# A change to a kernel

A Trainium2 kernel in raw Bass. Each change is traced through the code before it is run; then its result is given, and at the end why.

## The inputs

From the reference program:

~~~python
D_MODEL = 1024
BATCH = 1
SEQ = 512
DEPTH = 1
DEC_BATCH = 8
DEC_SEQ = 4
PAST_LEN = 4096
PAGE_SIZE = 128
MIX_WIDTH = D_MODEL
POOL_WIDTH = MIX_WIDTH // 2
POOL_WINDOWS = (2, 4, 8, 16)
POOL_GROUPS = len(POOL_WINDOWS)
POOL_GROUP_DIM = POOL_WIDTH // POOL_GROUPS
POOL_BUF = max(POOL_WINDOWS) - 1
SGU_WIDTH = MIX_WIDTH - POOL_WIDTH
SGU_HEADS = 4
SGU_HEAD_DIM = SGU_WIDTH // SGU_HEADS
CHUNK = 128
IN_WIDTH = POOL_WIDTH + 2 * SGU_WIDTH
N_EXPERTS = 32
TOP_K = 4
D_FF = D_MODEL
SWIGLU_LIMIT = 7.0
SWIGLU_ALPHA = 1.702
MOE_BLOCK = 128
PLE_DIM = 256
RMS_EPS = 1e-6
LN_EPS = 1e-5
kernel_name = "hybrid_pool_sgu_moe_decoder_step"
_drawn_inputs = setup_inputs
def setup_inputs(seed: int = 0) -> dict:
    key = jax.random.key(seed)
    ks = jax.random.split(key, 32)
    f32 = jnp.float32
    nrm = lambda k, shape, scale: jax.random.normal(k, shape, f32) * scale
    return {
        "x_prompt": nrm(ks[0], (BATCH, SEQ, D_MODEL), 1.0),
        "x_sample": nrm(ks[1], (DEC_BATCH, DEC_SEQ, D_MODEL), 1.0),
        "state_pool": nrm(ks[2], (DEPTH, DEC_BATCH, POOL_BUF, POOL_WIDTH), 1.0),
        "p_prompt": nrm(ks[3], (DEPTH, BATCH, SEQ, PLE_DIM), 1.0),
        "p_sample": nrm(ks[4], (DEPTH, DEC_BATCH, DEC_SEQ, PLE_DIM), 1.0),
        "norm_mix": 1.0 + nrm(ks[5], (DEPTH, D_MODEL), 0.01),
        "w_in": nrm(ks[6], (DEPTH, D_MODEL, IN_WIDTH), D_MODEL ** -0.5),
        "w_pool": nrm(ks[7], (DEPTH, POOL_GROUPS, POOL_GROUP_DIM, POOL_GROUP_DIM), POOL_GROUP_DIM ** -0.5),
        "pool_scale": 1.0 + nrm(ks[8], (DEPTH, POOL_GROUPS, POOL_GROUP_DIM), 0.1),
        "sgu_ln_g": 1.0 + nrm(ks[9], (DEPTH, SGU_HEADS, SGU_HEAD_DIM), 0.01),
        "sgu_ln_b": nrm(ks[10], (DEPTH, SGU_HEADS, SGU_HEAD_DIM), 0.01),
        "sgu_w": nrm(ks[11], (DEPTH, SGU_HEADS, CHUNK, CHUNK), CHUNK ** -0.5),
        "sgu_b": 1.0 + nrm(ks[12], (DEPTH, SGU_HEADS, CHUNK), 0.1),
        "w_out": nrm(ks[13], (DEPTH, MIX_WIDTH, D_MODEL), MIX_WIDTH ** -0.5),
        "norm_ffn": 1.0 + nrm(ks[14], (DEPTH, D_MODEL), 0.01),
        "w_router": nrm(ks[15], (DEPTH, D_MODEL, N_EXPERTS), D_MODEL ** -0.5),
        "b_router": nrm(ks[16], (DEPTH, N_EXPERTS), 0.01),
        "w_up": nrm(ks[17], (DEPTH, N_EXPERTS, D_MODEL, 2 * D_FF), D_MODEL ** -0.5),
        "b_up": nrm(ks[18], (DEPTH, N_EXPERTS, 2 * D_FF), 0.01),
        "w_down": nrm(ks[19], (DEPTH, N_EXPERTS, D_FF, D_MODEL), D_FF ** -0.5),
        "b_down": nrm(ks[20], (DEPTH, N_EXPERTS, D_MODEL), 0.01),
        "w_ple_gate": nrm(ks[21], (DEPTH, D_MODEL, D_MODEL), D_MODEL ** -0.5),
        "w_ple_proj": nrm(ks[22], (DEPTH, PLE_DIM, D_MODEL), PLE_DIM ** -0.5),
        "norm_final": 1.0 + nrm(ks[23], (D_MODEL,), 0.01),
    }
def setup_inputs(seed=0):
    import zlib
    import numpy as np
    out = dict(_drawn_inputs(seed))
    spreads = {}
    factors = {'sgu_ln_g': 19.588,
     'sgu_ln_b': 65.024,
     'b_up': 8.0,
     'b_down': 59.875,
     'norm_final': 194.799,
     'norm_mix': 2.748,
     'norm_ffn': 10.959,
     'b_router': 8.0}
    for name, (base, spread) in spreads.items():
        noise = np.random.default_rng([zlib.crc32(name.encode()), seed]).standard_normal(out[name].shape)
        drawn = base * np.exp(spread * noise) if base else spread * noise
        out[name] = __import__('jax').numpy.asarray(drawn.astype(out[name].dtype))
    for name, factor in factors.items():
        out[name] = (out[name] * factor).astype(out[name].dtype)
    return out
~~~

## The kernel

This version passes the check below. Parts that the changes do not touch are left out, as marked.

~~~python
from contextlib import ExitStack
import concourse.bass as bass
from concourse import mybir
F32 = mybir.dt.float32
F32R = mybir.dt.float32r
I32 = mybir.dt.int32
U32 = mybir.dt.uint32
ALU = mybir.AluOpType
ACT = mybir.ActivationFunctionType
AX = mybir.AxisListType
P = 128
RING = 6
SPLIT = 3
UP_CHUNKS = 8
DN_CHUNKS = 4
STEP_CHUNKS = UP_CHUNKS + DN_CHUNKS
FIRST_GATHER = 7
NO_ROW = 4096
def build(nc, x_prompt, x_sample, state_pool, p_prompt, p_sample, norm_mix, w_in, w_pool, pool_scale,
# ... lines 20 to 23 left out
    DB, DS = x_sample.shape[:2]
    NS = DB * DS
    T = SEQ + NS
    TT = SEQ // P + 1
    LAST = TT - 1
    NT = [P] * LAST + [NS]
# ... lines 30 to 34 left out
    KD = D // P
    IN = w_in.shape[2]
    SG = (IN - PW) // 2
    E = w_router.shape[2]
# ... lines 39 to 46 left out
    EXT = LEAD + SEQ + DB * SB
# ... lines 48 to 54 left out
    with ctx:
        def sb(name, shape, dt=F32, scope=ctx):
            return scope.enter_context(nc.sbuf_tensor(name, shape, dt))
        def sem(name):
            return ctx.enter_context(nc.semaphore(name))
# ... lines 60 to 135 left out
        with ExitStack() as s:
# ... lines 137 to 151 left out
            h2T = sb("h2T", [P, KD, P], scope=s)
# ... lines 153 to 207 left out
            before = sb("before", [P, P], scope=s)
# ... lines 209 to 222 left out
            over = sb("over", [P, E], scope=s)
# ... lines 224 to 266 left out
        ps = ctx.enter_context(nc.psum_tensor("ps", [P, 8, 512], F32))
# ... lines 268 to 286 left out
        h2_banks = ps[:, 4:6, :]
# ... lines 288 to 313 left out
        ld = {n: sem("ld_" + n) for n in (
            "gain w_v w_v2 w_z w_u small pool_w state sgu ln w_out gain2 router bias ple p gain_f w_out2 w_out3".split())}
# ... lines 316 to 338 left out
        s_route = sem("routing_ready")
# ... lines 340 to 342 left out
        s_out = sem("outputs_stored")
        ring = [sem(f"raw_landed_{i}") for i in range(RING)]
        s_hi = sem("chunk_hi")
        s_lo = sem("chunk_lo")
        s_hused = sem("chunk_hi_used")
        s_lused = sem("chunk_lo_used")
        s_mixlo = sem("mix_low_parts")
        s_gated = sem("gated_products")
        s_woh = sem("w_out_high_parts")
        s_wol = sem("w_out_low_parts")
        s_outa = sem("last_tile_half_summed")
# ... lines 354 to 359 stand in the diff
        s_lgd = sem("logits_scaled")
        s_rkp = sem("ranks_summed")
        s_rkd = sem("ranks_read")
        s_cntp = sem("counts_summed")
        s_cntd = sem("counts_read")
        s_pTp = sem("p_transposed")
        s_pTd = sem("pT_copied")
        s_slp = sem("slots_summed")
        s_sld = sem("slots_read")
        s_ple0p = sem("first_embedding_done")
        s_ple0d = sem("first_embedding_copied")
# ... lines 371 to 397 left out
        s_y = sem("y_rows_ready")
# ... lines 399 to 452 left out
        def _(sp):
# ... lines 454 to 478 left out
            load(w_router_sb[:], w_router[0].rearrange("(k p) e -> p k e", p=P), "router")
            load(b_router_sb[:], b_router[0].partition_broadcast(P), "router")
# ... lines 481 to 501 left out
            def load_up(J, s, e, c):
                raw_free(J, s)
                sp.dma_start(raw[:, slot(s), :], up_dram[bass.ds(e * UP_CHUNKS + c, 1), :, :].rearrange(
# ... lines 505 to 510 left out
            def step(J, e_up, e_dn):
                for c in range(UP_CHUNKS):
                    load_up(J, UP_CHUNKS + c, e_up, c)
                for c in range(DN_CHUNKS):
                    load_dn(J, 2 * UP_CHUNKS + c, e_dn, c)
# ... lines 516 to 528 left out
            for c in range(4, UP_CHUNKS):
# ... lines 530 to 532 left out
            with sp.Fori(0, E - 1) as J:
                step(J, J + 1, J)
            sp.wait_ge(s_route, 1)
            n_over = sp.value_load(over_i[0:1, 0:1], min_val=0, max_val=OVER)
            with sp.If(n_over > 0):
                with sp.Fori(0, OVER) as b:
                    with sp.If(b < n_over):
                        e_up = sp.value_load(block_expert_i[0:1, bass.ds(b + E, 1)], min_val=0, max_val=E - 1)
                        e_dn = sp.value_load(block_expert_i[0:1, bass.ds(b + (E - 1), 1)], min_val=0, max_val=E - 1)
                        step(b + (E - 1), e_up, e_dn)
            e_dn = sp.value_load(block_expert_i[0:1, bass.ds(n_over + (E - 1), 1)], min_val=0, max_val=E - 1)
            for c in range(DN_CHUNKS):
                load_dn(n_over + (E - 1), UP_CHUNKS + c, e_dn, c)
# ... lines 546 to 574 left out
        def _(pool):
            chain = [0]
            def link(ins):
                chain[0] += 1
                ins.then_inc(s_pchain, 1)
# ... lines 580 to 583 left out
            pool.affine_select(out=ident[:], in_=ident[:], compare_op=ALU.not_equal, fill=1.0, base=0,
# ... lines 585 to 590 left out
            pool.affine_select(out=sgu_w_sb[:], in_=sgu_w_sb[:], compare_op=ALU.is_ge, fill=0.0, base=0,
                               pattern=[[0, G], [-1, P]], channel_multiplier=1).then_inc(s_wpart, 1)
            link(pool.memset(same_seq[:], 1.0))
            link(pool.affine_select(out=same_seq[:], in_=same_seq[:], compare_op=ALU.is_ge, fill=0.0, base=0,
                                    pattern=[[-DS, DB], [0, DS]], channel_multiplier=1))
            pool.affine_select(out=same_seq[:], in_=same_seq[:], compare_op=ALU.is_ge, fill=0.0, base=DS - 1,
# ... lines 597 to 599 left out
            link(pool.iota(pos_iota[:], pattern=[[1, LEAD]], base=1, channel_multiplier=0,
# ... lines 601 to 605 left out
            pool.affine_select(out=before[:], in_=before[:], compare_op=ALU.is_gt, fill=0.0, base=0,
                               pattern=[[1, P]], channel_multiplier=-1).then_inc(s_const, 1)
            pool.iota(expert_iota[:], pattern=[[1, E]], base=0, channel_multiplier=0,
                      allow_small_or_imprecise_dtypes=True).then_inc(s_const, 1)
            pool.iota(slot_iota[:], pattern=[[1, P]], base=0, channel_multiplier=0,
                      allow_small_or_imprecise_dtypes=True).then_inc(s_const, 1)
            pool.iota(block_iota[:], pattern=[[1, NBLK]], base=0, channel_multiplier=0,
                      allow_small_or_imprecise_dtypes=True).then_inc(s_const, 1)
            link(pool.iota(row_code[:], pattern=[[TOPK * P, TT], [1, TOPK]], base=-NO_ROW, channel_multiplier=TOPK,
# ... lines 615 to 617 left out
            link(pool.iota(bias_row[:], pattern=[[0, 1]], base=0, channel_multiplier=1,
# ... lines 619 to 628 left out
            for g in range(G):
# ... lines 630 to 635 left out
                for i in range(g + 1):
# ... lines 637 to 639 left out
                    ins = pool.tensor_tensor(dst[:, lo:EXT], src[:, lo:EXT], src[:, lo - sh:EXT - sh], ALU.add)
                    if i < g:
                        link(ins)
                    else:
                        ins.then_inc(s_sum, 1)
# ... lines 645 to 657 left out
            last_token = pool.to_reg(T - 1)
            last_row = pool.to_reg(T * TOPK - 1)
            def gather(u, col):
                used = u if isinstance(u, int) else pool.to_reg(u)
                pool.wait_ge(s_xzero, 1)
                if not (isinstance(u, int) and u == 0):
                    pool.wait_ge(s_xtp, used)
                for t in range(TT):
                    pool.wait_ge(s_xrow[t], 16)
                pool.indirect_dma_start(x_rows[:], None, xn_dram[:, :], bass.IndirectOffsetOnAxis(ap=col, axis=0),
                                        bounds_check=last_token, oob_is_err=False).then_inc(s_gather, 16)
            def scatter(u):
                ready = u + 1 if isinstance(u, int) else pool.to_reg(u + 1)
                pool.wait_ge(s_route, 1)
                pool.wait_ge(s_stage, ready)
                pool.wait_ge(s_y, ready)
                pool.indirect_dma_start(y4_dram[:, :], bass.IndirectOffsetOnAxis(ap=scatter_col[:, 0:1], axis=0),
                                        y_rows[:], None,
                                        bounds_check=last_row, oob_is_err=False).then_inc(s_scat, 16)
            def step(J):
                pool.wait_ge(s_stage, J if isinstance(J, int) else pool.to_reg(J))
                gather(J + 2, gather_col[:, 0:1])
                scatter(J - 1)
            pool.wait_ge(s_code, 1)
            gather(0, token_of[:, 0:1])
            gather(1, token_of[:, 1:2])
            gather(2, token_of[:, 2:3])
            step(1)
            pool.wait_ge(s_route, 1)
            n_over = pool.value_load(over_i[0:1, 0:1], min_val=0, max_val=OVER)
            with pool.Fori(2, E - 1) as J:
                step(J)
            with pool.If(n_over > 0):
                with pool.Fori(0, OVER) as b:
                    with pool.If(b < n_over):
                        step(b + (E - 1))
# ... lines 694 to 699 left out
        def _(act):
# ... lines 701 to 708 left out
            def x_high(t):
                job_filled(act, ("xT", t))
                act.activation(xTh[:, :, t * P:t * P + NT[t]],
                               banks(("xT", t)).rearrange("p a (b n) -> p (a b) n", n=P)[:, :, 0:NT[t]],
                               ACT.Copy).then_inc(s_xh, 1)
            def w_v_high(i):
                act.wait_ge(ld[("w_v", "w_v2")[i]], 16)
                act.activation(w_v_hi[:, w_z_halves[i], :], w_v_sb[:, w_z_halves[i], :], ACT.Copy).then_inc(s_wvh, 1)
# ... lines 717 to 734 left out
            for i, ks in enumerate(w_z_halves):
                act.activation(w_z_hi[i][:], w_z_sb[:, ks, :], ACT.Copy).then_inc(s_wzh, 1)
# ... lines 737 to 739 left out
            act.activation(w_u_hi[:], w_u_sb[:], ACT.Copy).then_inc(s_wuh, 1)
            act.wait_ge(s_ext0, 2)
            act.wait_ge(s_emptied["V"], EMPTIED[("misc", 0)])
            for g in range(G):
# ... lines 744 to 746 left out
                act.activation(ext[:, g, LEAD:LEAD + HT], bank(name)[:, 0:HT], ACT.Copy)
                act.activation(ext[:, g, LEAD + HT:LEAD + SEQ], bank(name, 1)[:, 0:SEQ - HT], ACT.Copy)
                act.activation(new_cols[:, g, :], new, ACT.Copy)
                act.activation(ext[:, g, LEAD + SEQ:].rearrange("p (b s) -> p b s", b=DB)[:, :, LEAD:],
                               new.rearrange("p (b s) -> p b s", b=DB), ACT.Copy).then_inc(s_emptied["A"], 1)
            job_filled(act, ("newpool", 0))
            act.activation(pool_rows[0:PB, :], bank(("newpool", 0))[0:PB, :], ACT.Copy).then_inc(s_achain, 1)
            act.activation(pool_rows_s[0:NS, :], bank(("newpool", 0), 1)[0:NS, :], ACT.Copy).then_inc(s_emptied["A"], 1)
# ... lines 755 to 759 left out
            for g in range(G):
                name = ("u", g)
                if g == LASTG:
                    act.wait_ge(ld["w_out"], 16)
                    act.wait_ge(s_pout, 16 * POOL_STORES)
                    act.activation(w_out_hi0[:], w_out_a[:, 0], ACT.Copy).then_inc(s_woh, 1)
                    act.activation(w_out_hi1[:], w_out_a[:, 1], ACT.Copy).then_inc(s_woh, 1)
# ... lines 767 to 771 left out
            act.activation(w_out_hi23[:], w_out_a[:, 2:4], ACT.Copy).then_inc(s_woh, 1)
# ... lines 773 to 778 left out
            for i in range(2):
                act.wait_ge(ld[("w_out2", "w_out3")[i]], 16)
                act.activation(w_out_hi_b[:, 2 * i:2 * i + 2], w_out_b[:, 2 * i:2 * i + 2], ACT.Copy).then_inc(s_woh, 1)
            def square2(t):
                act.wait_ge(s_outd, t + 1)
                act.wait_ge(s_sq, TT + t)
                act.activation(junk2[:], resid[:, t, :], ACT.Square, accum_out=sq2[:, t:t + 1]).then_inc(s_sq, 1)
            def bias_high():
                act.wait_ge(ld["bias"], 80)
                act.activation(bias_hl[0:2 * E, 0:2 * FF], bias_raw[0:2 * E, 0:2 * FF], ACT.Copy)
                act.activation(bias_hl[0:3 * E, 2 * FF:], bias_raw[0:3 * E, 2 * FF:], ACT.Copy).then_inc(s_bias_hi, 1)
            def exponentials(t):
                act.wait_ge(s_top, t + 1)
                act.activation(exps[:, t, :], top8[:, t, 0:TOPK], ACT.Exp, bias=neg_max[:, t:t + 1],
                               accum_out=exp_sum[:, t:t + 1]).then_inc(s_exp, 1)
# ... lines 794 to 803 stand in the diff
            act.wait_ge(s_pTp, 1)
            act.activation(pT[:, :, 0:SEQ], ps[:, 0:KP, :], ACT.Copy).then_inc(s_pTd, 1)
            act.wait_ge(s_pTp, 2)
            act.activation(pT[:, :, SEQ:T], ps[:, 3, 0:KP * NS].rearrange("p (k n) -> p k n", n=NS), ACT.Copy).then_inc(s_pTd, 1)
            def hi_part(J, s):
                wait_landed(act, J, s)
                wait_split_used(act, s_hused, J, s)
                if not (isinstance(J, int) and STEP_CHUNKS * J + s < SPLIT):
                    wait_lo(act, J, s - SPLIT)
                act.activation(w_hi[:, s % SPLIT, :], raw[:, slot(s), :], ACT.Copy).then_inc(s_hi, 1)
            exponentials(LAST)
# ... lines 815 to 817 left out
            act.wait_ge(s_lgp, TT)
# ... lines 819 to 822 left out
            act.activation(ple0[:], ple_banks.rearrange("p a n -> p (a n)"), ACT.Copy).then_inc(s_ple0d, 1)
            def xT_high(u):
                act.wait_ge(s_xtp, u + 1)
                act.activation(xT_hi[:].rearrange("p k n -> p (k n)"), tp, ACT.Copy).then_inc(s_xhi, 1)
            def aT_high(u):
                act.wait_ge(s_atp, u + 1)
                act.activation(aT_hi[:].rearrange("p k n -> p (k n)"), tp, ACT.Copy).then_inc(s_ahi, 1)
# ... lines 830 to 832 left out
            def y_out(u, chunks):
# ... lines 834 to 836 left out
                act.activation(y_rows[:], dn, ACT.Copy).then_inc(s_y, 1)
            def step(J, first=False):
                for x in range(STEP_CHUNKS):
                    hi_part(J, UP_CHUNKS + x)
                    if x == 0 and first:
                        swish(0)
                    if x == 1 and first:
                        act.wait_ge(s_gTp, 1)
                        act.activation(gatesT[:], gates_banks.rearrange("p a n -> p (a n)")[:, 0:T], ACT.Copy).then_inc(s_gthi, 1)
                    if x == 2 and not first:
                        y_out(J - 1, STEP_CHUNKS * J + UP_CHUNKS)
                    if x == 4:
                        aT_high(J)
                xT_high(J + 2)
                swish(J + 1)
            xT_high(0)
            for s in range(3, UP_CHUNKS):
                hi_part(0, s)
            act.wait_ge(s_lused, UP_CHUNKS)
            xT_high(1)
            step(0, first=True)
            step(1)
            act.wait_ge(s_route, 1)
            n_over = act.value_load(over_i[0:1, 0:1], min_val=0, max_val=OVER)
            with act.Fori(2, E - 1) as J:
                step(J)
            with act.If(n_over > 0):
                with act.Fori(0, OVER) as b:
                    with act.If(b < n_over):
                        step(b + (E - 1))
            J = n_over + (E - 1)
            def gate_high(c):
                wait_landed(act, J, STEP_CHUNKS + c)
                act.activation(gate_hi[c][:].rearrange("p j n -> p (j n)"), raw[:, slot(c), :], ACT.Copy).then_inc(s_ghi, 1)
            hi_part(J, UP_CHUNKS)
            hi_part(J, UP_CHUNKS + 1)
            act.wait_ge(s_lused, J * STEP_CHUNKS + UP_CHUNKS)
            aT_high(J)
            y_out(n_over + (E - 2), J * STEP_CHUNKS + UP_CHUNKS)
            hi_part(J, UP_CHUNKS + 2)
            hi_part(J, UP_CHUNKS + 3)
            act.wait_ge(s_act, n_over + E)
            act.wait_ge(s_xlo, n_over + (E + 1))
            def ple_out(t):
# ... lines 881 to 883 left out
                act.activation(ple[t][0:NT[t]], pair(PLE_BANK[t])[0:NT[t]].rearrange("p a n -> p (a n)"),
                               ACT.Copy).then_inc(s_ple, 1)
# ... lines 886 to 894 left out
            def x2_high(i):
# ... lines 896 to 899 left out
                act.activation(x2T_hi[:, i % 2, :, 0:n],
                               x2_bank(i).rearrange("p a (b n) -> p (a b) n", n=P)[:, :, 0:n], ACT.Copy).then_inc(s_x2h, 1)
# ... lines 902 to 918 left out
            act.activation(gate[0:NS, 0, :], gate_bank(0)[NS:2 * NS].rearrange("p a n -> p (a n)"), ACT.Copy).then_inc(s_glow, 1)
# ... lines 920 to 935 left out
            act.activation(out_rows[:, LAST % 2, 512:], out_rows[:, LAST % 2, 512:], ACT.Copy,
                           scale=rstd3[:, LAST:LAST + 1]).then_inc(s_orow_b, 1)
        @block.tensor
        def _(pe):
# ... lines 940 to 1052 left out
            pe.wait_ge(ld["router"], 32)
            pe.wait_ge(s_const, 11)
            def out_part(i, ks, part):
                n = NT[i]
                first = part == 0 and ks[0] == 0
                last = part == 2 and ks[-1] == KD - 1
                if first:
# ... lines 1060 to 1063 left out
                    else:
                        pe.wait_ge(s_outd, i - 1)
# ... lines 1066 to 1076 left out
                for b in range(2):
                    for k in ks:
                        cols = slice(i * P, i * P + n)
                        if part == 1:
                            rows_k = mix_low(k)[:, cols]
                        else:
                            rows_k = ext_hi[:, k, LEAD + i * P:LEAD + i * P + n] if k < G else uT_hi[:, k - G, cols]
                        w = w_out_lo(k) if part == 2 else w_out_hi(k)
                        mm = pe.matmul(out_banks(i)[0:n, b, :], rows_k, w[:, b * 512:(b + 1) * 512], start=(first and k == 0),
                                       stop=(last and k == KD - 1), skip_group_check=True)
                if last:
                    mm.then_inc(s_outp, 1)
# ... lines 1089 to 1100 stand in the diff
                if t == 0:
                    pe.wait_ge(s_emptied["A"], EMPTIED[("u", LASTG)])
                else:
                    pe.wait_ge(s_lgd, t)
                pe.wait_ge(s_h2d, t + 1)
                pe.wait_ge(s_wr, 1)
                for k in range(KD):
                    mm = pe.matmul(logits_bank[:, 0:E], h2T[:, k, :], w_router_sb[:, k, :], start=(k == 0), stop=(k == KD - 1))
                mm.then_inc(s_lgp, 1)
            def ranks(t):
                n = NT[t]
                if t > 0:
                    pe.wait_ge(s_rkd, t)
                    pe.wait_ge(s_mask, t)
                for i in range(t):
                    pe.matmul(rank_bank[:, 0:E], ones_r[:], mask[:, i, :], start=(i == 0), stop=False)
                pe.wait_ge(s_mask, t + 1)
                pe.matmul(rank_bank[:, 0:E], before_r[0:n, :], mask[0:n, t, :], start=(t == 0), stop=True).then_inc(s_rkp, 1)
            def slots(t):
                if t == 0:
                    pe.wait_ge(s_outd, TT)
# ... lines 1122 to 1130 left out
                    for i in range(2):
                        out_part(i, ks, part)
            for part in range(3):
                out_part(0, halves[1], part)
            out_part(1, halves[1], 0)
            h2_transposes(0)
            out_part(1, halves[1], 1)
            router(0)
            out_part(1, halves[1], 2)
            for i in range(2, TT):
# ... lines 1141 to 1154 stand in the diff
                for k in range(KP):
                    mm = pe.transpose(ps[:, k, t * P:(t + 1) * P], p_sb[:, t, k * P:(k + 1) * P], ident[:])
            mm.then_inc(s_pTp, 1)
            h2_transposes(LAST)
            for k in range(KP):
                mm = pe.transpose(ps[:, 3, k * NS:(k + 1) * NS], p_sb[0:NS, LAST, k * P:(k + 1) * P], ident[0:NS, 0:NS])
            mm.then_inc(s_pTp, 1)
            def embedding(out, t, bs=(0, 1)):
                pe.wait_ge(ld["ple"], 16)
                for b in bs:
# ... lines 1165 to 1170 left out
            router(LAST)
# ... lines 1172 to 1174 left out
            ranks(LAST)
            pe.wait_ge(s_lgd, TT)
            for t in range(TT):
                mm = pe.matmul(count_cols, ones_r[0:NT[t], :], mask[0:NT[t], t, :], start=(t == 0), stop=(t == LAST))
            mm.then_inc(s_cntp, 1)
            slots(LAST)
            def gates_transposes():
                pe.wait_ge(s_gates, 1)
                pe.wait_ge(s_ple0d, 1)
                for t in range(TT):
                    mm = pe.transpose(gates_banks[:, t // 4, (t % 4) * P:(t % 4) * P + NT[t]],
# ... lines 1186 to 1192 stand in the diff
                        mm = pe.matmul(over_sum, (over_picks_a, over_picks_b)[k // 2][:, k % 2, t, :], over_rows[:, t, k, :],
                                       start=(k == 0 and t == 0), stop=(k == TOPK - 1 and t == LAST))
                mm.then_inc(s_overps, 1)
            def x_transposes(u):
                pe.wait_ge(s_gather, 16 * u + 16)
                if not (isinstance(u, int) and u <= 1):
                    pe.wait_ge(s_alo, u - 1)
                elif u == 1:
                    pe.wait_ge(s_xlo, 1)
                for k in range(KD):
                    mm = pe.transpose(tp[:, k * P:(k + 1) * P], x_rows[:, k * P:(k + 1) * P], ident[:])
                mm.then_inc(s_xtp, 1)
# ... lines 1205 to 1210 left out
            def hi_products(J, s, out, parts, fresh=False, late_low=0):
                wait_hi(pe, J, s)
                for xs in (0, 1):
                    if xs == 1 and late_low:
                        pe.wait_ge(s_xlo, late_low)
                    for xh, xl, base, width in parts:
                        for c in range(0, width, 512):
                            mm = pe.matmul(out[:, c:c + 512], (xh, xl)[xs], w_hi[:, s % SPLIT, base + c:base + c + 512],
                                           start=(fresh and xs == 0 and base == 0), stop=False, skip_group_check=True)
                mm.then_inc(s_hused, 1)
            def lo_products(J, s, out, parts, last):
                wait_lo(pe, J, s)
                for k, (xh, xl, base, width) in enumerate(parts):
                    for c in range(0, width, 512):
                        mm = pe.matmul(out[:, c:c + 512], xh, w_lo[:, s % SPLIT, base + c:base + c + 512],
# ... lines 1226 to 1246 left out
            def up_lo(J, s, c):
                lo_products(J, s, *up_args(c), c == UP_CHUNKS - 1)
# ... lines 1249 to 1252 left out
            def dn_start(u):
                pe.wait_ge(s_ahi, u + 1)
                pe.wait_ge(s_alo, u + 1)
                if not (isinstance(u, int) and u == 0):
                    pe.wait_ge(s_y, u)
            def step(J, first=False, over=False):
                up_start(J + 1, late_low=first)
                for c in range(UP_CHUNKS):
                    up_hi(J, UP_CHUNKS + c, c, late_low=J + 2 if first and c == 0 else 0)
                    if c > 0:
                        up_lo(J, UP_CHUNKS + c - 1, c - 1)
                    elif not first:
                        dn_lo(J, UP_CHUNKS - 1, DN_CHUNKS - 1)
                    if c == 1:
                        a_transposes(J)
                    if c == 5 and over:
                        over_slots()
                for c in range(DN_CHUNKS):
                    if c == 0:
                        if first:
                            pe.wait_ge(s_gTd, 1)
                        if over:
                            pe.wait_ge(s_overd, 1)
                        dn_start(J)
                    dn_hi(J, 2 * UP_CHUNKS + c, c)
                    if c > 0:
                        dn_lo(J, 2 * UP_CHUNKS + c - 1, c - 1)
                    else:
                        up_lo(J, 2 * UP_CHUNKS - 1, UP_CHUNKS - 1)
                        x_transposes(J + 2)
            pe.wait_ge(s_bias, 2)
            pe.wait_ge(s_bzero, 2)
            pe.wait_ge(s_sld, 1)
            up_bias(0, 0)
            up_bias(0, 1)
            embedding(ple_banks, 0, bs=(1,)).then_inc(s_ple0p, 1)
            pe.wait_ge(s_cntd, 1)
            x_transposes(0)
            pe.wait_ge(s_xhi, 1)
            for c in range(UP_CHUNKS):
# ... lines 1293 to 1307 stand in the diff
                    with pe.If(b < n_over):
                        step(b + (E - 1))
            J = n_over + (E - 1)
            a_transposes(J)
            dn_lo(J, UP_CHUNKS - 1, DN_CHUNKS - 1)
            def b_down_sum(j):
                t = BORD[j]
                if j > 0:
                    pe.wait_ge(s_bd, j if BD_BANK[j] == 2 else j - 1)
                for b in range(2):
                    mm = pe.matmul(pair(BD_BANK[j])[0:NT[t], b, :], gatesT[:, t * P:t * P + NT[t]],
# ... lines 1319 to 1327 left out
            for c in range(DN_CHUNKS):
                dn_hi(J, UP_CHUNKS + c, c)
                if c > 0:
                    dn_lo(J, UP_CHUNKS + c - 1, c - 1)
            dn_lo(J, UP_CHUNKS + DN_CHUNKS - 1, DN_CHUNKS - 1)
# ... lines 1333 to 1389 left out
        def _(dve):
            chain = [0]
            def link(ins):
                chain[0] += 1
                ins.then_inc(s_chain, 1)
# ... lines 1395 to 1407 left out
            def x_low(t):
                dve.wait_ge(s_xh, t + 1)
                cols = slice(t * P, t * P + NT[t])
                ins = dve.tensor_tensor(xTl[:, :, cols], banks(("xT", t)).rearrange("p a (b n) -> p (a b) n", n=P)[:, :, 0:NT[t]],
                                        xTh[:, :, cols].bitcast(F32), ALU.subtract)
                ins.then_inc(s_emptied["V"], 1)
# ... lines 1414 to 1427 left out
            def layernorm_stats(t):
                n = NT[t]
                dve.wait_ge(s_emptied["A"], EMPTIED[("v", t)])
                for h in range(G):
                    ins = dve.bn_stats(stats[0:n, h, :], v_sb[0:n, t, h * P:(h + 1) * P])
                link(ins)
                for h in range(G):
                    ins = dve.bn_aggr(mean_var[0:n, t, h, :], stats[0:n, h, :])
                link(ins)
# ... lines 1437 to 1462 left out
            def layernorm_apply(t):
                n = NT[t]
                dve.wait_ge(s_lnr, t + 1)
                for h in range(G):
                    v = v_sb[0:n, t, h * P:(h + 1) * P]
                    ins = dve.tensor_scalar(v, v, mean_var[0:n, t, h, 0:1], ln_rstd[0:n, t, h:h + 1], ALU.subtract, ALU.mult)
                link(ins)
# ... lines 1470 to 1521 left out
            for h in range(G):
                few = bank(name)[0:NS, h * DS:(h + 1) * DS].rearrange("p (o s) -> p o s", o=1).to_broadcast([NS, DB, DS])
                ins = dve.tensor_tensor(block_w[0:NS, h, :].rearrange("p (b s) -> p b s", b=DB), few, same_seq[0:NS], ALU.mult)
            ins.then_inc(s_emptied["V"], 1)
            dve.wait_ge(s_const, 1 + G)
            link(dve.reciprocal(head_fix[:], head_fix[:]))
            for g, w in enumerate(WINDOWS):
                ins = dve.tensor_scalar(head_fix[:, g, :], head_fix[:, g, :], float(w), None, ALU.mult)
            link(ins)
# ... lines 1531 to 1552 left out
            def logits_top(t):
                dve.wait_ge(s_lgp, t + 1)
# ... lines 1555 to 1571 left out
            def ranks(t):
                dve.wait_ge(s_rkp, t + 1)
                dve.tensor_tensor(route_tmp[:, t], chosen[:, t],
                                  rank_bank[:, 0:E].rearrange("p (o e) -> p o e", o=1).to_broadcast([P, TOPK, E]),
                                  ALU.mult).then_inc(s_rkd, 1)
                dve.wait_ge(s_rkd, t + 1)
                link(dve.tensor_reduce(pos[:, t, :], route_tmp[:, t], AX.X, ALU.add))
                dve.tensor_tensor(picks[:, :, t, :], slot_iota[:].rearrange("p (o n) -> p o n", o=1).to_broadcast([P, TOPK, P]),
                                  pos[:, t, :].rearrange("p (k o) -> p k o", o=1).to_broadcast([P, TOPK, P]),
                                  ALU.is_equal).then_inc(s_picks, 1)
            dve.wait_ge(ld["gain2"], 16)
            dve.wait_ge(s_const, 11)
            dve.wait_ge(ld["router"], 32)
# ... lines 1585 to 1589 left out
            link(dve.tensor_copy(cur_expert[:], expert_iota[:, 0:1]))
            dve.tensor_scalar(oh_up[:], bias_row[:, 0:1].to_broadcast([P, P]), cur_expert[:, 0:1], None,
                              ALU.is_equal).then_inc(s_oh, 1)
            w_out_low(4)
            w_out_low(5)
            dve.wait_ge(s_bias_hi, 1)
            dve.wait_ge(s_bzero, 2)
            dve.tensor_tensor(bias_hl[E:2 * E, 0:2 * FF], bias_raw[E:2 * E, 0:2 * FF],
                              bias_hl[E:2 * E, 0:2 * FF].bitcast(F32), ALU.subtract).then_inc(s_bias, 1)
            dve.tensor_tensor(bias_hl[2 * E:3 * E, 2 * FF:], bias_raw[2 * E:3 * E, 2 * FF:],
                              bias_hl[2 * E:3 * E, 2 * FF:].bitcast(F32), ALU.subtract).then_inc(s_bias, 1)
# ... lines 1601 to 1613 stand in the diff
                if i >= 1:
                    dve.wait_ge(s_xrow[i - 1], 16)
                dve.scalar_tensor_tensor(out=xn2[:], in0=resid[:, i, :], scalar=rstd2[:, i:i + 1], in1=gain2[:],
                                         op0=ALU.mult, op1=ALU.mult).then_inc(s_xn, 1)
            logits_top(LAST)
            def lo_part(J, s):
                wait_split_used(dve, s_lused, J, s)
                wait_hi(dve, J, s)
                dve.tensor_tensor(w_lo[:, s % SPLIT, :], raw[:, slot(s), :], w_hi[:, s % SPLIT, :].bitcast(F32),
                                  ALU.subtract).then_inc(s_lo, 1)
            def by_choice(a):
                return a.rearrange("p t (k o) -> p t k o", o=1)
            def per_expert(a):
                return a.rearrange("p t (o e) -> p t o e", o=1).to_broadcast([P, TT, TOPK, E])
            def over_pick(k):
                dve.tensor_tensor((over_picks_a, over_picks_b)[k // 2][:, k % 2],
                                  slot_iota[:].rearrange("p (o n) -> p o n", o=1).to_broadcast([P, TT, P]),
                                  over_pos[:, :, k:k + 1].to_broadcast([P, TT, P]), ALU.is_equal).then_inc(s_overpicks, 1)
            ranks(LAST)
            dve.wait_ge(s_slp, 1)
            dve.tensor_scalar(code_of[:, 0:E], slot_cols, float(NO_ROW), None, ALU.add).then_inc(s_sld, 1)
            dve.wait_ge(s_sld, 1)
# ... lines 1636 to 1642 stand in the diff
            for m in range(2, TT):
                if m > 2:
                    dve.scalar_tensor_tensor(out=over_depth[:], in0=pos[:], scalar=float(m * P), in1=over_depth[:],
                                             op0=ALU.is_ge, op1=ALU.add)
                link(dve.scalar_tensor_tensor(out=over[:], in0=count[:], scalar=float(m * P + 1), in1=over[:],
                                              op0=ALU.is_ge, op1=ALU.add))
            link(dve.tensor_tensor_scan(over_end[:], ones[:, 0:E], over[:], 0.0, ALU.mult, ALU.add))
            dve.tensor_copy(over_i[:], over_end[:, E - 1:E])
            dve.scalar_tensor_tensor(out=over_pos[:], in0=over_depth[:], scalar=float(-P), in1=pos[:], op0=ALU.mult, op1=ALU.add)
            link(dve.tensor_tensor(over_from[:], over_end[:], over[:], ALU.subtract))
            dve.tensor_scalar(over_pos[:], over_pos[:], float(P), None, ALU.subtract)
            dve.memset(gates[:, :, 3, :], 0.0)
            dve.wait_ge(s_exp, TT)
            link(dve.reciprocal(exp_rcp[:], exp_sum[:]))
            link(dve.tensor_tensor(topw[:], exps[:], exp_rcp[:].rearrange("p (t o) -> p t o", o=1).to_broadcast([P, TT, TOPK]),
# ... lines 1658 to 1663 stand in the diff
            LINKS = 1
            moe = {"base": 0, "n": 0}
            def mlink(ins):
                moe["n"] += 1
                ins.then_inc(s_chain, 1)
                dve.wait_ge(s_chain, moe["base"] + moe["n"])
            def stage_scatter(u):
                if not (isinstance(u, int) and u == 0):
                    dve.wait_ge(s_scat, 16 * u)
                return dve.tensor_copy(scatter_col[:], code_of[:, bass.ds(u, 1)])
# ... lines 1674 to 1693 left out
            def activation(u):
                dve.wait_ge(s_gs, u + 1)
                dve.wait_ge(s_lin, u + 1)
                dve.scalar_tensor_tensor(out=lin[:], in0=lin[:], scalar=1.0, in1=glu[:], op0=ALU.add,
                                         op1=ALU.mult).then_inc(s_act, 1)
            over_cmp = route_tmp[:].rearrange("p t k e -> p (t k) e")[:, 0:OVER + 2, :]
            def over_routing(x):
# ... lines 1701 to 1712 left out
                    mlink(dve.tensor_tensor(over_cmp,
                                            over_end[:].rearrange("p (o e) -> p o e", o=1).to_broadcast([P, OVER + 2, E]),
                                            block_iota[:, 0:OVER + 2].rearrange("p (b o) -> p b o", o=1).to_broadcast([P, OVER + 2, E]),
                                            ALU.is_le))
                if x == 8:
                    mlink(dve.tensor_reduce(block_expert[:, E:], over_cmp, AX.X, ALU.add))
                    dve.tensor_copy(block_expert_i[:], block_expert[:]).then_inc(s_route, 1)
                    dve.wait_ge(s_route, 1)
            def over_codes():
                dve.wait_ge(s_overps, 1)
# ... lines 1723 to 1729 stand in the diff
                    lo_part(J, UP_CHUNKS + x)
                    if first and x == 2:
# ... lines 1732 to 1738 stand in the diff
                    if over and x == 7:
                        over_codes()
                    if x == 4:
                        aT_low(J)
                    if x == 6:
                        stage(J)
                    if x == 9:
                        clamps(J + 1, STEP_CHUNKS * J + 2 * UP_CHUNKS)
                        bias_picks(J + 2)
                    if x == 10:
                        xT_low(J + 2)
                activation(J + 1)
            moe["base"] = chain[0]
            for c in range(1, UP_CHUNKS):
                lo_part(0, c)
                if c == 1:
                    mlink(dve.tensor_reduce(gates[:, :, 0, :], route_tmp[:].rearrange("p t k e -> p t e k"), AX.X, ALU.add))
                    for g in range(1, 3):
                        ins = dve.tensor_copy(gates[:, :, g, :], gates[:, :, 0, :])
                    ins.then_inc(s_gates, 1)
                if c == 3:
                    bias_picks(1)
                if c == 5:
                    mlink(dve.tensor_tensor(route_tmp[:], chosen[:],
                                            over_from[:].rearrange("p (o a e) -> p o a e", o=1, a=1).to_broadcast([P, TT, TOPK, E]),
                                            ALU.mult))
# ... lines 1765 to 1775 stand in the diff
                assert moe["n"] == LINKS
            with dve.If(n_over > 0):
                with dve.Fori(0, OVER) as b:
                    with dve.If(b < n_over):
                        moe["base"] = (b + (E - 1)) * LINKS + before_steps
                        moe["n"] = 0
                        step(b + (E - 1))
            J = n_over + (E - 1)
            def b_down_add(j):
                t = BORD[j]
# ... lines 1786 to 1793 left out
            for x in range(DN_CHUNKS):
                lo_part(J, UP_CHUNKS + x)
# ... lines 1796 to 1807 left out
            def tlink(ins):
                tail[0] += 1
                ins.then_inc(s_tchain, 1)
                dve.wait_ge(s_tchain, tail[0])
            def combine(i, ks=range(TOPK)):
# ... lines 1813 to 1816 left out
                for k in ks:
                    if k % 2 == 0:
                        dve.wait_ge(s_yk[i % YB][k // 2], 16 * (i // YB + 1))
                    ins = dve.scalar_tensor_tensor(out=x, in0=yk[:, k, :], scalar=topw[0:n, t, k:k + 1], in1=x,
                                                   op0=ALU.mult, op1=ALU.add)
                    if k < TOPK - 1:
                        tlink(ins)
                    else:
                        ins.then_inc(s_comb, 1)
# ... lines 1826 to 1903 left out
~~~

## The check

Each version is built for the chip and then run in the instruction-level simulator with its race detector on. The run must end, and the outputs must be finite and agree with the reference within bounds. A version can fail by a data race, a semaphore race, a deadlock, NaN or inf, wrong values, a read of memory that it has not written, or a refusal by the build. The simulator fills memory that was never written with NaN and refuses most reads of bytes that still belong to an earlier tile.

## Change 1, to the kernel above

~~~diff
--- before.py
+++ after.py
@@ -354,6 +354,8 @@
         s_pout = sem("pools_stored")
         s_outp = sem("out_summed")
         s_outd = sem("out_added")
+        s_outh = sem("last_tile_half_added")
+        s_h2h = sem("last_tile_half_transposed")
         s_h2p = sem("h2_transposed")
         s_h2d = sem("h2T_copied")
         s_lgp = sem("logits_summed")
@@ -794,10 +796,11 @@
             bias_high()
             for t in range(TT):
                 square2(t)
-                if t >= 1:
-                    act.wait_ge(s_lgp, t)
-                act.wait_ge(s_h2p, t + 1)
-                act.activation(h2T[:], h2_banks.rearrange("p a (b n) -> p (a b) n", n=P), ACT.Copy).then_inc(s_h2d, 1)
+                if t < LAST:
+                    if t >= 1:
+                        act.wait_ge(s_lgp, t)
+                    act.wait_ge(s_h2p, t + 1)
+                    act.activation(h2T[:], h2_banks.rearrange("p a (b n) -> p (a b) n", n=P), ACT.Copy).then_inc(s_h2d, 1)
                 if t > 0:
                     exponentials(t - 1)
             act.wait_ge(s_sq, 2 * TT)
@@ -1089,12 +1092,18 @@
                 elif i == LAST and part == 2:
                     mm.then_inc(s_outa, 1)
             def h2_transposes(t):
-                pe.wait_ge(s_outd, t + 1)
+                if t < LAST:
+                    pe.wait_ge(s_outd, t + 1)
+                else:
+                    pe.wait_ge(s_outh, 1)
                 if t == 0:
                     pe.wait_ge(s_emptied["V"], EMPTIED[("gating", LASTG)])
                 else:
                     pe.wait_ge(s_h2d, t)
                 for k in range(KD):
+                    if t == LAST and k == KD // 2:
+                        mm.then_inc(s_h2h, 1)
+                        pe.wait_ge(s_outd, TT)
                     mm = pe.transpose(h2_banks[:, k // 4, (k % 4) * P:(k % 4 + 1) * P], resid[:, t, k * P:(k + 1) * P], ident[:])
                 mm.then_inc(s_h2p, 1)
             def router(t):
@@ -1141,14 +1150,14 @@
                 out_part(i, halves[0], 0)
                 if i == 2:
                     ranks(0)
+                h2_transposes(i - 1)
                 out_part(i, halves[0], 1)
-                h2_transposes(i - 1)
                 out_part(i, halves[0], 2)
+                router(i - 1)
                 out_part(i, halves[1], 0)
-                router(i - 1)
                 out_part(i, halves[1], 1)
+                ranks(i - 1)
                 out_part(i, halves[1], 2)
-                ranks(i - 1)
             pe.wait_ge(ld["p"], 32)
             pe.wait_ge(s_outd, LAST)
             for t in range(LAST):
@@ -1186,7 +1195,7 @@
                                       gates[0:NT[t], t].rearrange("p g e -> p (g e)"), ident[0:NT[t], 0:NT[t]])
                 mm.then_inc(s_gTp, 1)
             def over_slots():
-                pe.wait_ge(s_y, 1)
+                pe.wait_ge(s_y, 2)
                 for k in range(TOPK):
                     pe.wait_ge(s_overpicks, k + 1)
                     for t in range(TT):
@@ -1293,15 +1302,15 @@
                 up_hi(0, c, c, late_low=int(c == 0))
                 if c > 0:
                     up_lo(0, c - 1, c - 1)
-                if c == UP_CHUNKS - 2:
-                    x_transposes(1)
             up_lo(0, UP_CHUNKS - 1, UP_CHUNKS - 1)
+            x_transposes(1)
             gates_transposes()
             step(0, first=True)
-            step(1, over=True)
+            step(1)
+            step(2, over=True)
             pe.wait_ge(s_route, 1)
             n_over = pe.value_load(over_i[0:1, 0:1], min_val=0, max_val=OVER)
-            with pe.Fori(2, E - 1) as J:
+            with pe.Fori(3, E - 1) as J:
                 step(J)
             with pe.If(n_over > 0):
                 with pe.Fori(0, OVER) as b:
@@ -1601,13 +1610,22 @@
             for i in range(TT):
                 if i > 0:
                     logits_top(i - 1)
+                if i == LAST:
+                    ranks(LAST - 1)
                 dve.wait_ge(s_outp, i + 1)
                 for b in range(2):
                     x = resid[0:NT[i], i, b * 512:(b + 1) * 512]
                     ins = dve.tensor_tensor(x, x, out_banks(i)[0:NT[i], b, :], ALU.add)
+                    if i == LAST and b == 0:
+                        ins.then_inc(s_outh, 1)
                 ins.then_inc(s_outd, 1)
-                if i > 0:
+                if 0 < i < LAST:
                     ranks(i - 1)
+                if i == LAST:
+                    dve.wait_ge(s_h2h, 1)
+                    dve.tensor_copy(h2T[:, 0:KD // 2, :], h2_banks[:, 0, :].rearrange("p (b n) -> p b n", n=P))
+                    dve.wait_ge(s_h2p, TT)
+                    dve.tensor_copy(h2T[:, KD // 2:, :], h2_banks[:, 1, :].rearrange("p (b n) -> p b n", n=P)).then_inc(s_h2d, 1)
                 dve.wait_ge(s_sq, TT + i + 1)
                 dve.tensor_scalar(var2[:, i:i + 1], sq2[:, i:i + 1], 1.0 / D, NORM_EPS, ALU.mult, ALU.add).then_inc(s_var, 1)
                 dve.wait_ge(s_rstd, TT + i + 1)
@@ -1636,7 +1654,6 @@
             dve.tensor_scalar(token_of[:, 0:E], code_of[:, 0:E], 2, None, ALU.logical_shift_right).then_inc(s_code, 1)
             dve.wait_ge(s_cntp, 1)
             dve.tensor_copy(count[:], count_cols).then_inc(s_cntd, 1)
-            lo_part(0, 0)
             dve.wait_ge(s_cntd, 1)
             dve.tensor_scalar(over_depth[:], pos[:], float(2 * P), None, ALU.is_ge)
             link(dve.tensor_scalar(over[:], count[:], float(P + 1), None, ALU.is_ge))
@@ -1658,6 +1675,7 @@
                                    ALU.mult))
             link(dve.tensor_tensor(route_tmp[:], chosen[:], by_choice(topw[:]).to_broadcast([P, TT, TOPK, E]), ALU.mult))
             dve.tensor_copy(block_expert[:, 0:E], expert_iota[:])
+            lo_part(0, 0)
             dve.wait_ge(s_xhi, 1)
             dve.tensor_tensor(xT_lo[:].rearrange("p k n -> p (k n)"), tp, xT_hi[:].rearrange("p k n -> p (k n)").bitcast(F32),
                               ALU.subtract).then_inc(s_xlo, 1)
@@ -1723,7 +1741,7 @@
                 mlink(dve.tensor_scalar(code_of[:, E:], over_sum, float(NO_ROW), None, ALU.add))
                 dve.tensor_scalar(token_of[:, E:], code_of[:, E:], 2, None, ALU.logical_shift_right).then_inc(s_overd, 1)
                 dve.wait_ge(s_overd, 1)
-            def step(J, first=False, over=False):
+            def step(J, first=False, second=False, over=False):
                 for x in range(STEP_CHUNKS):
                     if x == 1 and first:
                         activation(0)
@@ -1732,7 +1750,7 @@
                         dve.wait_ge(s_gthi, 1)
                         dve.tensor_tensor(gatesT[E:2 * E, :], gates_banks[E:2 * E].rearrange("p a n -> p (a n)")[:, 0:T],
                                           gatesT[E:2 * E, :].bitcast(F32), ALU.subtract).then_inc(s_gTd, 1)
-                    if first:
+                    if first and x < 4 or second and x >= 4:
                         over_routing(x)
                     if over and x < TOPK:
                         over_pick(x)
@@ -1765,11 +1783,12 @@
             clamps(0, UP_CHUNKS)
             xT_low(1)
             step(0, first=True)
-            step(1, over=True)
-            before_steps = moe["base"] + moe["n"] - 2 * LINKS
+            step(1, second=True)
+            step(2, over=True)
+            before_steps = moe["base"] + moe["n"] - 3 * LINKS
             dve.wait_ge(s_route, 1)
             n_over = dve.value_load(over_i[0:1, 0:1], min_val=0, max_val=OVER)
-            with dve.Fori(2, E - 1) as J:
+            with dve.Fori(3, E - 1) as J:
                 moe["base"] = J * LINKS + before_steps
                 moe["n"] = 0
                 step(J)
~~~

### Trace

1. Hunks in order.
   - New semaphores `s_outh` and `s_h2h`.
   - ACT stops copying `h2T` for tile LAST and drops two waits there.
   - PE `h2_transposes(LAST)` waits `s_outh` first, increments `s_h2h` halfway, then waits `s_outd` at TT.
   - PE loop over `i` from 2: `h2_transposes`, `router` and `ranks` move one part earlier.
   - `over_slots` waits `s_y` at 2.
   - `x_transposes(1)` moves after the last `up_lo(0, ...)`. PE runs steps 0, 1, 2 statically, the third with `over=True`, and its Fori starts at 3.
   - DVE: `ranks(LAST - 1)` moves before the final add, the halves of `resid` signal separately, and DVE makes the last `h2T` copy in two pieces from banks 4 and 5.
   - DVE: `lo_part(0, 0)` moves later.
   - DVE: `over_routing(x)` runs for x < 4 in step 0 and x >= 4 in step 1. Picks and codes move to step 2, and `before_steps` subtracts 3 * LINKS.

2. Is the halved transpose complete? T is 512 + 32, so TT = 5 and LAST = 4, with KD = 8. The `b == 0` add writes `resid` columns 0..511 and increments `s_outh`. Transposes k = 0..3 read those columns and write bank 4. At k = 4, `mm` is still transpose 3, so `s_h2h` marks bank 4 complete. PE then waits `s_outd` at 5 and writes bank 5 with k = 4..7. DVE reads bank 4 after `s_h2h` and bank 5 after `s_h2p` reaches 5. The Trainium skill's page on PSUM makes a collision a matter of one bank and quadrant, so bank 4 read against bank 5 written is clean.

3. Can DVE overwrite `h2T` while router(3) reads it? ACT formerly waited `s_lgp` at 4. DVE now calls `logits_top(LAST - 1)` first, and its `dve.wait_ge(s_lgp, t + 1)` is 4. That covers router(3), which itself waited for ACT's fourth `s_h2d`. The DVE increment of `s_h2d` is thus ordered after all four from ACT, and router(4) waits for 5. VectorE is strict FIFO, so the increment on the second copy follows the first. Closed.

4. Does the new tile order lock?
   - For i = 4, PE `ranks(3)` needs `s_mask` at 4, from DVE `logits_top(3)`, which needs router(3), issued earlier on PE. DVE `ranks(3)` needs `s_rkp` at 4 and now precedes its wait for `s_outp` at 5. PE issues `ranks(3)` before the last out part, so it proceeds.
   - For i = 2, `h2_transposes(1)` waits `s_outd` at 2, which needs only `s_outp` at 2 and router(0), both issued already.
   - For the last tile, DVE waits `s_h2h` after issuing both adds, and ACT's `square2(4)` needs only `s_outd` and its own chain.

   No cycle here.

5. Is the overflow sum in order on PE and DVE? `over_slots` in step 2 waits `s_y` at 2, given by ACT `y_out(1, ...)` at step 2, x = 2. The sum precedes `dn_start(2)`, which follows `s_overd`. Picks at step 2 follow the routing of steps 0 and 1. The chain formula at J = 3 gives base + n after three static steps, so the numbering is continuous. ACT and Pool still start their Fori at 2, which only changes unrolling.

6. Who needs `s_route`, and when? Its printed increment is in `over_routing`, under `if x == 8:`, on the copy to `block_expert_i`. Before the change this ran in step 0 at x = 8. The new guard `if first and x < 4 or second and x >= 4` puts it in step 1 at x = 8.
   The waiters are SP after its main Fori, ACT after `step(1)`, PE after `step(2, over=True)`, DVE after its static steps, and Pool inside `scatter(u)` before every scatter, beginning with u = 0.

7. Does the Pool wait matter to DVE before step 1, x = 8? Pool `step(1)` waits `s_stage` at 1, gathers 3, then calls `scatter(0)`: `pool.wait_ge(s_route, 1)`, `s_stage` at 1, `s_y` at 1, and the DMA raises `s_scat` to 16. On DVE, `if x == 6: stage(J)` runs in every step, and `stage_scatter(u)` has `if not (isinstance(u, int) and u == 0): dve.wait_ge(s_scat, 16 * u)`.
   The body of `stage` is left out. Its index is fixed by Pool: `scatter(0)` accepts `s_stage` at 1 and reads `scatter_col`, so the first stage call, in DVE step 0, must place column 0. The second call, in step 1, places column 1. It therefore waits `s_scat` at 16.

8. Running it:
   - DVE step 0: x = 0..3 route partly, x = 6 stages column 0 with no wait on `s_scat`, and `s_stage` = 1. `s_route` = 0 at the end.
   - Pool: gathers 0, 1, 2, `step(1)`, gather 3, then `scatter(0)` stops on `s_route` at 1.
   - DVE step 1: x = 4 and 5 run `over_routing`; x = 6 reaches `stage(1)` and waits `s_scat` at 16, which is still 0.
   - `over_routing(8)` lies behind that wait on the same in-order queue.

   Could another Pool DMA fill `s_scat`? The only printed scatter is the blocked one. Could `s_route` rise elsewhere? DVE itself waits for 1 right after the x = 8 copy, and every other engine's wait is for 1, so this is likely its single increment. The cycle is DVE on `s_scat`, Pool on `s_route`, DVE at x = 8. In the old order x = 8 of step 0 came before x = 6 of step 1, so no cycle existed.

9. Remaining places. `lo_part(0, 0)` moves ahead of the `s_xhi` wait. PE needs `s_lo` only from `up_lo(0, 0)`, and the intervening DVE work waits on `s_cntd` and `s_exp`, which do not need chunk 0's low part. `x_transposes(1)` now follows the whole of the up products issued before step 0; ACT waits `s_lused` at UP_CHUNKS before `xT_high(1)`, and `up_lo(0, 7)` is issued before it. Both proceed.

10. Weighing: the last-tile rewrite is ordered by `s_lgp`, `s_h2h` and `s_h2p`. The split of `over_routing` closes a wait cycle between DVE and Pool that every schedule meets in step 1, before any output is finished. The only unseen part is the body of `stage`, whose index Pool's counts pin. The forecast is a deadlock.

Verdict before the run: it deadlocks (chance of passing: 4 in 100).

### Result

The version deadlocked.

~~~text
DeadlockException: Deadlock detected!
simulate(): machine quiescent with 15 timeline(s) still parked — deadlock:
  Core 0: DVE waits for PL, PL waits for DVE.
  The program has branches, so an instruction said to be still to come may never run.
  Core 0: DVE is stuck at I-4890 (TensorCopy, kernel.py:1691): y_rows_stored (Sem220) is 0 and must be >= 16. PL I-688 (DMACopy, kernel.py:676) would add 16, but comes 1 instruction after I-687, where PL is stuck; 4 more instructions would add to it.
  Core 0: PL is stuck at I-687 (EventSemaphore, just before kernel.py:676): routing_ready (Sem153) is 0 and must be >= 1. DVE I-4899 (TensorCopy, kernel.py:1737) would add 1, but comes 6 instructions after I-4890, where DVE is stuck.
  Core 0: PE is stuck at I-3067 (Matmult, kernel.py:1234): chunk_lo (Sem165) is 27 and must be >= 28. DVE I-4893 (TensorTensor, kernel.py:1640) w
~~~

## Trying a fix

Step 8 found this: DVE's I-4890 is `stage(1)` wanting `y_rows_stored` at 16, and PL's I-687 is `scatter(0)` wanting `routing_ready` at 1. PE's `chunk_lo` wait trails DVE. The routing's last part must precede x = 6 of step 1.

~~~diff
--- before.py
+++ after.py
@@ -1751,6 +1751,8 @@
                         dve.tensor_tensor(gatesT[E:2 * E, :], gates_banks[E:2 * E].rearrange("p a n -> p (a n)")[:, 0:T],
                                           gatesT[E:2 * E, :].bitcast(F32), ALU.subtract).then_inc(s_gTd, 1)
-                    if first and x < 4 or second and x >= 4:
+                    if first and x < 4:
                         over_routing(x)
+                    if second and x < 5:
+                        over_routing(x + 4)
                     if over and x < TOPK:
                         over_pick(x)
~~~

Parts 4 to 8 now run at x = 0 to 4 of step 1, in unchanged order, so `s_route` rises before `stage(1)` waits. Pool can then issue `scatter(0)` once `y_out(0)` has raised `s_y`. The chain count stays continuous, since every `mlink` still runs once. Picks and codes in step 2 were never reached by the failing run; left-out buffer reuse there is the main remaining risk, a modest one. Chance of passing: 85 in 100.

The patched version passed the check.

The pass confirms that the wait cycle is gone and that picks and codes in step 2 complete; the patched version was not run on a chip. The patch cures the fault and keeps the split over two steps and one part per x; it only moves parts 4 to 8 from x = 4 to 8 of step 1 to x = 0 to 4. "must precede x = 6 of step 1" is too strong: with the `s_route` wait in `scatter(u)` kept, the last part need only precede the call `stage(J)`, and within x = 6 `over_routing` already stands ahead of that call. "every `mlink` still runs once" rests on left-out lines of `over_routing`.

## Why change 1 failed

The deciding rule comes from the code and the message: no wait on DVE ahead of an increment may depend on work that waits for that increment, since VectorE's queue is strict FIFO by the Trainium skill's PSUM page. Before the change, the whole of `over_routing` stood in step 0, ahead of the first `stage` that waits on `s_scat`. A chip would hang too, since the debugging page lists unsatisfiable semaphore waits as a cause of hangs; not run.

The trace in hindsight. The forecast was right, by the real cause; steps 6 to 8 decided it. Step 4 is false twice. It says `s_outd` at 2 "needs only `s_outp` at 2 and router(0)", but DVE also passes `dve.wait_ge(s_sq, TT + i + 1)` and `dve.wait_ge(s_rstd, TT + i + 1)` for i = 0 first. It says `square2(4)` "needs only `s_outd` and its own chain", but ACT issues `exponentials(2)` before it, which waits `s_top` at 3. Step 6's list leaves out Pool's own `pool.wait_ge(s_route, 1)` before its `value_load`. Step 9 says `lo_part(0, 0)` "moves ahead of the `s_xhi` wait", but it already stood ahead of that wait and only moved later; the step also checks PE alone, while ACT's `hi_part(0, 3)` waits for that low part through `wait_lo(act, J, s - SPLIT)`. Step 10 says that the body of `stage` is "the only unseen part", but most of `over_routing` is left out too. Its "before any output is finished" is unsupported: ACT passes `act.wait_ge(s_pout, 16 * POOL_STORES)`, on the semaphore named "pools_stored", before step 0. Step 7 took the `stage` index from Pool's counts because its body is left out; step 8 inferred a single `s_route` increment. The message bears out the index, and the patched version's pass agrees with both.

To carry over. When a change moves a semaphore's increment later in a software pipeline, take each wait on that semaphore on other engines and check that none of them guards work for which the incrementing engine waits ahead of the new place.
